# A change to a kernel

A Trainium2 kernel in raw Bass. Each change is traced through the code before it is run; then its result is given, and at the end why.

## The inputs

From the reference program:

~~~python
D_MODEL = 1024
BATCH = 1
SEQ = 1024
DEPTH = 1
D_MIX = D_MODEL
ATTN_WIDTH = D_MIX // 2
CONV_WIDTH = D_MIX - ATTN_WIDTH
DV = 128
N_ATTN_HEADS = ATTN_WIDTH // DV
DK = DV // 2
ROT_DIM = DK // 4
ROPE_THETA = 500000.0
Q_COLS = N_ATTN_HEADS * 2 * DK
K_COLS = N_ATTN_HEADS * 2 * DK
V_COLS = N_ATTN_HEADS * DV
IN_COLS = Q_COLS + K_COLS + V_COLS + 3 * CONV_WIDTH
CONV_K = 3
Q_BLOCK = 128
NORM_EPS = 1e-6
N_GROUPS = 4
EXPERTS_PER_GROUP = 8
N_EXPERTS = N_GROUPS * EXPERTS_PER_GROUP
TOP_K = 2
D_FF_EXPERT = D_MODEL // 2
MOE_BLOCK = 256
kernel_name = "hymba_diffattn_shortconv_hiermoe"
_drawn_inputs = setup_inputs
def setup_inputs(seed: int = 0) -> dict:
    key = jax.random.key(seed)
    ks = jax.random.split(key, 24)
    f32 = jnp.float32
    def nrm(k, shape, scale):
        return jax.random.normal(k, shape, f32) * scale
    def gain(k, shape):
        return 1.0 + 0.02 * jax.random.normal(k, shape, f32)
    x = jax.random.normal(ks[0], (BATCH, SEQ, D_MODEL), f32)
    offsets = jax.random.randint(ks[1], (BATCH, 1), 0, 1024, dtype=jnp.int32)
    positions = (offsets + jnp.arange(SEQ, dtype=jnp.int32)[None, :]).astype(jnp.int32)
    return {
        "x": x,
        "positions": positions,
        "attn_norm_gain": gain(ks[2], (DEPTH, D_MODEL)),
        "w_in": nrm(ks[3], (DEPTH, D_MODEL, IN_COLS), D_MODEL ** -0.5),
        "q_norm_gain": gain(ks[4], (DEPTH, DK)),
        "k_norm_gain": gain(ks[5], (DEPTH, DK)),
        "lambda_q1": nrm(ks[6], (DEPTH, DK), 0.1),
        "lambda_k1": nrm(ks[7], (DEPTH, DK), 0.1),
        "lambda_q2": nrm(ks[8], (DEPTH, DK), 0.1),
        "lambda_k2": nrm(ks[9], (DEPTH, DK), 0.1),
        "subln_gain": gain(ks[10], (DEPTH, DV)),
        "conv_w": nrm(ks[11], (DEPTH, CONV_K, CONV_WIDTH), CONV_K ** -0.5),
        "conv_out_gain": gain(ks[12], (DEPTH, CONV_WIDTH)),
        "w_out": nrm(ks[13], (DEPTH, D_MIX, D_MODEL), D_MIX ** -0.5),
        "ffn_norm_gain": gain(ks[14], (DEPTH, D_MODEL)),
        "w_group_router": nrm(ks[15], (DEPTH, D_MODEL, N_GROUPS), D_MODEL ** -0.5),
        "w_expert_router": nrm(ks[16], (DEPTH, N_GROUPS, D_MODEL, EXPERTS_PER_GROUP), D_MODEL ** -0.5),
        "w_gate": nrm(ks[17], (DEPTH, N_EXPERTS, D_MODEL, D_FF_EXPERT), D_MODEL ** -0.5),
        "w_up": nrm(ks[18], (DEPTH, N_EXPERTS, D_MODEL, D_FF_EXPERT), D_MODEL ** -0.5),
        "w_down": nrm(ks[19], (DEPTH, N_EXPERTS, D_FF_EXPERT, D_MODEL), D_FF_EXPERT ** -0.5),
    }
def setup_inputs(seed=0):
    import zlib
    import numpy as np
    out = dict(_drawn_inputs(seed))
    spreads = {}
    factors = {'q_norm_gain': 3.172,
     'k_norm_gain': 3.496,
     'lambda_q1': 2.882,
     'lambda_k2': 6.07,
     'subln_gain': 11.991,
     'conv_out_gain': 10.747,
     'ffn_norm_gain': 6.108}
    for name, (base, spread) in spreads.items():
        noise = np.random.default_rng([zlib.crc32(name.encode()), seed]).standard_normal(out[name].shape)
        drawn = base * np.exp(spread * noise) if base else spread * noise
        out[name] = __import__('jax').numpy.asarray(drawn.astype(out[name].dtype))
    for name, factor in factors.items():
        out[name] = (out[name] * factor).astype(out[name].dtype)
    return out
~~~

## The kernel

This version passes the check below. Parts that the changes do not touch are left out, as marked.

~~~python
from contextlib import ExitStack
import concourse.bass as bass
from concourse import mybir
F32 = mybir.dt.float32
F32R = mybir.dt.float32r
BF16 = mybir.dt.bfloat16
U32 = mybir.dt.uint32
I32 = mybir.dt.int32
ALU = mybir.AluOpType
ACT = mybir.ActivationFunctionType
AX = mybir.AxisListType
P = 128
# ... lines 13 to 37 left out
MASKED = -1e30
SLOTS = 96
MORE = (T - 1) // SLOTS
SPARE = (T * TOP_K - E) // SLOTS
BLOCKS = E + SPARE
NO_TOKEN = T
KB = 1024
RING = 15
HI = 4
def tile_order():
    order = []
    for e in range(E):
        order += [(e, q) for q in range(4)]
        order += [(e - 1, q) for q in (4, 5)] if e >= 1 else []
    return order + [(E - 1, q) for q in (4, 5)]
ORDER = tile_order()
PLACE = {tile: i for i, tile in enumerate(ORDER)}
class Shared:
    pass
class Order:
    def __init__(self, eng, sem):
        self.eng, self.sem, self.n, self.start, self.i, self.steps = eng, sem, 0, 0, None, 0
    def value(self, n):
        return self.start + n if self.i is None else self.i * self.steps + (self.start + n)
    def mark(self, ins):
        ins.then_inc(self.sem, 1)
        self.n += 1
        return self.n
    def wait(self, n):
        self.eng.wait_ge(self.sem, self.value(n))
    def then(self, ins):
        self.wait(self.mark(ins))
    def enter(self, i, steps):
        self.start, self.n, self.i, self.steps = self.start + self.n, 0, i, steps
    def leave(self, times):
        assert self.n == self.steps, (self.n, self.steps)
        self.start, self.n, self.i = self.start + times * self.steps, 0, None
def layer_kernel(nc, x, positions, attn_norm_gain, w_in, q_norm_gain, k_norm_gain, lambda_q1,
                 lambda_k1, lambda_q2, lambda_k2, subln_gain, conv_w, conv_out_gain, w_out,
                 ffn_norm_gain, w_group_router, w_expert_router, w_gate, w_up, w_down, out):
    ctx = ExitStack()
    with ctx:
        base = nc.sbuf_base
        slab = 207 * KB
        ctx.enter_context(nc.sbuf_tensor("slab", [P, slab], mybir.dt.uint8))
        base = -(-base // 32) * 32
        def at(name, kb, shape, dtype=F32):
            return nc.alloc_sbuf_tensor_at(name, shape, dtype, offset=base + int(kb * KB))
        ps = ctx.enter_context(nc.psum_tensor("banks", [P, 8, 512], F32))
        def sem(name):
            return ctx.enter_context(nc.semaphore(name))
        xn2_rows = nc.dram_tensor("xn2_rows", [T, D], F32, kind="Internal").ap()
# ... lines 90 to 97 stand in the diff
        sin2 = at("sin2", 2, [P, NT, ROT])
        qk_gain = at("qk_gain", 2.5, [P, 2, 2, DK])
        conv_taps = at("conv_taps", 3.5, [P, CT, 4])
        sub_gain = at("sub_gain", 3.625, [P, 1])
        neg_lam = at("neg_lam", 3.65625, [P, 1])
        neg_half = at("neg_half", 3.6875, [P, NT])
        ones_col = at("ones_col", 3.71875, [P, 1])
        eps_qk = at("eps_qk", 3.75, [P, NT])
        eps_o = at("eps_o", 3.78125, [P, 1])
        rstd_c = at("rstd_c", 4, [P, NT])
        pos_i = at("pos_i", 4.03125, [P, NT], I32)
        inv_var = at("inv_var", 4.03125, [P, NT])
        rstd_x = at("rstd_x", 4.0625, [P, NT])
        ss_x = at("ss_x", 4.09375, [P, NT])
        ang = at("ang", 4.125, [P, NT, 8])
        angc = at("angc", 4.375, [P, NT, 8])
        turns = at("turns", 4.625, [P, NT, 8])
        lam4 = at("lam4", 5, [P, 4, DK])
        lamt = at("lamt", 6, [P, DK])
        posf = at("posf", 6.25, [P, NT])
        freqs = at("freqs", 6.3125, [P, 8])
        lamd = at("lamd", 6.375, [P, 4])
        xT_hi = [at(f"xT_hi{h}", 8 + 32 * h, [P, KC, T // 2], F32R) for h in range(2)]
        xT_lo = [at(f"xT_lo{h}", 24 + 32 * h, [P, KC, T // 2], F32R) for h in range(2)]
        kvq = at("kvq", 72, [P, NT, 2048])
        kvq_r = at("kvq_r", 72, [P, NT, 2048], F32R)
        mixC = at("mixC", 136, [P, CT, T])
        x_stage = [at(f"x_stage{t}", 76 + 8 * (NT - 1 - t), [P, D]) for t in range(NT)]
        xn = [at(f"xn{b}", 72 + 8 * b, [P, D]) for b in range(2)]
        gain1_c = at("gain1_c", 3.8125, [P, KC])
        squares = at("squares", 96, [P, D])
        q_raw = at("q_raw", 152, [P, KC, 3, P])
        q_lo = at("q_lo", 152, [P, KC, 3 * P], F32R)
        q_hi = at("q_hi", 164, [P, KC, 3 * P], F32R)
        c_raw = [at(f"c_raw{b}", 176 + 4 * b, [P, KC, P]) for b in range(2)]
        c_lo = [at(f"c_lo{b}", 176 + 4 * b, [P, KC, P], F32R) for b in range(2)]
        c_hi = [at(f"c_hi{b}", 184 + 4 * b, [P, KC, P], F32R) for b in range(2)]
        c_sb = at("c_sb", 192, [P, 512])
        cu = at("cu", 194, [P, 514])
        conv_sq = at("conv_sq", 196.5, [P, T])
        bz_sq = at("bz_sq", 200.5, [P, 512])
        qk_scaled = at("qk_scaled", 202.5, [P, 4, DK])
        qk_sq = at("qk_sq", 203.5, [P, 4, DK])
        rot_a = at("rot_a", 204.5, [P, 4, ROT])
        rot_b = at("rot_b", 204.75, [P, 4, ROT])
        k_tm = [at(f"k_tm{b}", (205, 5)[b], [P, 2, 2, DK]) for b in range(2)]
        wo_hi = [at(f"wo_hi{n}", 40 - 32 * n, [P, CT, D], F32R) for n in range(2)]
        wo_lo = [at(f"wo_lo{n}", 56 - 32 * n, [P, CT, D], F32R) for n in range(2)]
        wo_raw = [at(f"wo_raw{n}", 56 - 32 * n, [P, CT, D]) for n in range(2)]
        probs = [at(f"probs{b}", 152 + 4 * b, [P, T]) for b in range(2)]
        probs1 = at("probs_m1", 160, [P, T])
        q_dup = [at(f"q_dup{b}", 1.5 + b, [P, 2, 2, DK]) for b in range(2)]
# ... lines 150 to 187 left out
        silu = at("silu", 190, [SLOTS, FF])
        y_sb = [at(f"y_sb{b}", 192 + 4 * b, [SLOTS, D]) for b in range(2)]
        table_i = at("table_i", 200, [SLOTS, BLOCKS], U32)
        table_w = at("table_w", 200.25, [SLOTS, BLOCKS])
        spare_xT = at("spare_xT", 168, [P, KC, SLOTS])
        spare_hT = at("spare_hT", 171, [P, FC, SLOTS])
        idx_spare = at("idx_spare", 200.5, [SLOTS, 1], U32)
        w_spare = at("w_spare", 200.53125, [SLOTS, 1])
        spare_n = at("spare_n", 200.5625, [P, 1], I32)
        spare_e = at("spare_e", 200.59375, [P, SPARE], I32)
        kept = [[4.0625, 5.0], [5.5, 6.5], [205.5625, 206.5]]
        hot = place(at, kept, "hot", [P, TOP_K, NT, E], BF16)
        iota_r = place(at, kept, "iota_r", [P, SLOTS])
        place_1 = place(at, kept, "place_1", [P, TOP_K, E])
        iota_f = place(at, kept, "iota_f", [P, E])
        key = place(at, kept, "key", [P, E])
        el = place(at, kept, "el", [P, E])
        cnt = place(at, kept, "cnt", [P, E])
        sum_a = place(at, kept, "sum_a", [P, E], BF16)
        weight = place(at, kept, "weight", [P, TOP_K, NT])
        slot = place(at, kept, "slot", [P, TOP_K, NT])
        tok = place(at, kept, "tok", [P, NT])
        group_max = place(at, kept, "group_max", [P, 1])
        low = place(at, kept, "low", [P, 1])
        top = place(at, kept, "top", [P, TOP_K])
        shifted_g = place(at, kept, "shifted_g", [P, GROUPS])
        outside = place(at, kept, "outside", [P, GROUPS])
        gate_sum = place(at, kept, "gate_sum", [P, NT])
        ratio_2 = place(at, kept, "ratio_2", [P, NT])
        gate_all = place(at, kept, "gate_all", [P, NT])
        gain2_c = place(at, kept, "gain2_c", [P, KC])
        iota_b = at("iota_b", 1.5, [P, SPARE])
        full = at("full", 1.625, [P, MORE])
        table_parts = sem("table_parts")
        table_summed = sem("table_summed")
        loaded = [sem(f"loaded{r}") for r in range(RING)]
        hi_ready = sem("hi_ready")
        lo_ready = sem("lo_ready")
        used = sem("used")
        def load_part(eng, e, q, buffer, done):
            if q < 4:
                rows_of = (w_gate, w_up)[q % 2][0, bass.ds(e, 1)].rearrange("a (p c) n -> p (a c) n", c=KC)
                eng.dma_start(buffer[:].rearrange("p (c n) -> p c n", c=4),
                              rows_of[:, 4 * (q // 2):4 * (q // 2) + 4, :]).then_inc(done, 16)
            else:
                rows_of = w_down[0, bass.ds(e, 1)].rearrange("a (p c) n -> p (a c) n", c=FC)
                eng.dma_start(buffer[:].rearrange("p (c n) -> p c n", c=2),
                              rows_of[:, 2 * (q - 4):2 * (q - 4) + 2, :]).then_inc(done, 16)
        def load_tile(eng, i):
            e, q = ORDER[i]
            load_part(eng, e, q, raw[i % RING], loaded[i % RING])
# ... lines 239 to 245 stand in the diff
        s.conv_w, s.conv_out_gain, s.w_out, s.ffn_norm_gain = conv_w, conv_out_gain, w_out, ffn_norm_gain
        s.w_group_router, s.w_expert_router, s.out_rows, s.xn2_rows = w_group_router, w_expert_router, out_rows, xn2_rows
        s.cos2, s.sin2, s.qk_gain, s.conv_taps, s.sub_gain = cos2, sin2, qk_gain, conv_taps, sub_gain
        s.neg_lam, s.neg_half, s.ones_col, s.eps_qk, s.eps_o = neg_lam, neg_half, ones_col, eps_qk, eps_o
        s.rstd_c, s.pos_i, s.rstd_x, s.ss_x, s.ang, s.angc = rstd_c, pos_i, rstd_x, ss_x, ang, angc
        s.turns, s.lam4, s.lamt, s.posf, s.freqs, s.lamd = turns, lam4, lamt, posf, freqs, lamd
        s.xT_hi, s.xT_lo, s.kvq, s.kvq_r, s.mixC = xT_hi, xT_lo, kvq, kvq_r, mixC
        s.x_stage, s.xn, s.gain1_c, s.squares = x_stage, xn, gain1_c, squares
        s.q_raw, s.q_lo, s.q_hi, s.c_raw, s.c_lo, s.c_hi = q_raw, q_lo, q_hi, c_raw, c_lo, c_hi
        s.c_sb, s.cu, s.conv_sq, s.bz_sq = c_sb, cu, conv_sq, bz_sq
        s.qk_scaled, s.qk_sq, s.rot_a, s.rot_b, s.k_tm = qk_scaled, qk_sq, rot_a, rot_b, k_tm
        s.wo_hi, s.wo_lo, s.wo_raw, s.probs, s.probs1, s.q_dup = wo_hi, wo_lo, wo_raw, probs, probs1, q_dup
        s.mapsT, s.qt_hi, s.qt_lo, s.ma_hi, s.ma_lo = mapsT, qt_hi, qt_lo, ma_hi, ma_lo
        s.mc_hi, s.mc_lo, s.h_sb, s.hn, s.hnT = mc_hi, mc_lo, h_sb, hn, hnT
        s.gain2, s.w_route, s.logits, s.o_sb, s.o_sq, s.inv_var = gain2, w_route, logits, o_sb, o_sq, inv_var
        s.qk_ss, s.qk_rstd, s.neg_max, s.sums, s.inv_sums = qk_ss, qk_rstd, neg_max, sums, inv_sums
        s.ratio, s.o_ss, s.o_rstd, s.h_ss, s.h_rstd = ratio, o_ss, o_rstd, h_ss, h_rstd
        s.load_tile, s.load_part = load_tile, load_part
        s.landed, s.used = landed, used
        s.at, s.in_slot, s.entry, s.places_a, s.chosen_a = at, in_slot, entry, places_a, chosen_a
        s.hot, s.place_1, s.iota_f, s.key, s.el, s.sum_a = hot, place_1, iota_f, key, el, sum_a
        s.iota_r, s.tok, s.weight, s.slot = iota_r, tok, weight, slot
        s.group_max, s.low, s.top, s.shifted_g, s.outside = group_max, low, top, shifted_g, outside
        s.gate_sum, s.ratio_2, s.gate_all, s.gain2_c = gate_sum, ratio_2, gate_all, gain2_c
        s.cnt, s.iota_b, s.full, s.rows = cnt, iota_b, full, rows
        s.hi_ready, s.w_lo, s.raw, s.w_hi, s.lo_ready = hi_ready, w_lo, raw, w_hi, lo_ready
        s.loaded, s.table_parts, s.table_summed, s.table_i = loaded, table_parts, table_summed, table_i
        s.table_w = table_w
        s.spare_n, s.spare_e, s.idx_spare = spare_n, spare_e, idx_spare
        s.w_spare, s.y_sb, s.hidT_hi, s.rT_hi, s.silu = w_spare, y_sb, hidT_hi, rT_hi, silu
        s.hidT_lo, s.rT_lo, s.hid, s.spare_xT = hidT_lo, rT_lo, hid, spare_xT
        s.spare_hT = spare_hT
        s.rows_in = [sem(f"rows_in{b}") for b in range(2)]
        x = experts(nc, sem, s)
# ... lines 280 to 286 stand in the diff
    taps_in = sem("taps_in")
    x_in = [sem(f"x_in{n}") for n in range(5)]
    qw_in = sem("qw_in")
    cw_in = [sem(f"cw_in{b}") for b in range(2)]
    wo_in = [sem(f"wo_in{n}") for n in range(2)]
    h_in = [sem(f"h_in{b}") for b in range(2)]
    gain2_in = sem("gain2_in")
    route_in = sem("route_in")
    h_stored = [sem(f"h_stored{b}") for b in range(2)]
    hn_stored = sem("hn_stored")
    consts = sem("consts")
    x_squared = sem("x_squared")
    x_rstd_ready = sem("x_rstd_ready")
    xn_ready = sem("xn_ready")
    xn_turned = sem("xn_turned")
    xhi_ready = sem("xhi_ready")
    xlo_ready = sem("xlo_ready")
    angles_ready = sem("angles_ready")
    sines_ready = sem("sines_ready")
    tables_ready = sem("tables_ready")
    lam_dots = sem("lam_dots")
    lam_exp = sem("lam_exp")
    q_hi_ready = sem("q_hi_ready")
    q_lo_ready = sem("q_lo_ready")
    c_hi_ready = sem("c_hi_ready")
    c_lo_ready = sem("c_lo_ready")
    projected = sem("projected")
    qk_squared = sem("qk_squared")
    v_copied = sem("v_copied")
    ss_ready = sem("ss_ready")
    qk_rstd_ready = sem("qk_rstd_ready")
    qk_read = sem("qk_read")
    rotated = sem("rotated")
    qk_done = sem("qk_done")
    k_turned = sem("k_turned")
    k_hi_ready = sem("k_hi_ready")
    k_ready = sem("k_ready")
    unit_done = sem("unit_done")
    c_copied = sem("c_copied")
    cu_ready = sem("cu_ready")
    bz_ready = sem("bz_ready")
    bz_squared = sem("bz_squared")
    sq_added = sem("sq_added")
    conv_summed = sem("conv_summed")
    conv_mean = sem("conv_mean")
    conv_rstd = sem("conv_rstd")
    q_doubled = sem("q_doubled")
    q_turned = sem("q_turned")
    qt_hi_ready = sem("qt_hi_ready")
    qt_ready = sem("qt_ready")
    scores = [sem(f"scores{m}") for m in range(2)]
    max_ready = [sem(f"max_ready{m}") for m in range(2)]
# ... lines 339 to 451 left out
    with nc.Block() as block:
# ... lines 453 to 544 left out
        def _(pool):
            own = Order(pool, pool_own)
            def rstd_x(t):
                pool.wait_ge(x_squared, t + 1)
                own.then(pool.tensor_scalar(s.ss_x[:, t:t + 1], s.ss_x[:, t:t + 1], 1.0 / D, EPS, ALU.mult, ALU.add))
                pool.tensor_tensor(s.rstd_x[:, t:t + 1], s.ss_x[:, t:t + 1], s.neg_half[:, t:t + 1], ALU.pow).then_inc(x_rstd_ready, 1)
            def rotate(p):
# ... lines 552 to 556 left out
                pool.wait_ge(rotated, p)
                own.mark(pool.tensor_tensor(s.rot_a[:], qk[:, :, 0:ROT],
                                            s.cos2[:, i:i + 1, :].to_broadcast([P, 4, ROT]), ALU.mult))
                own.mark(pool.tensor_tensor(s.rot_b[:, :, 0:half], qk[:, :, half:ROT],
                                            s.sin2[:, i:i + 1, 0:half].to_broadcast([P, 4, half]), ALU.mult))
                own.then(pool.tensor_tensor(s.rot_b[:, :, half:ROT], qk[:, :, 0:half],
                                            s.sin2[:, i:i + 1, half:ROT].to_broadcast([P, 4, half]), ALU.mult))
                pool.tensor_tensor(qk[:, :, 0:ROT], s.rot_a[:], s.rot_b[:], ALU.add).then_inc(rotated, 1)
            def rstd_qk(p):
                b = p % 2
                pool.wait_ge(ss_ready, p + 1)
                own.then(pool.tensor_tensor(s.qk_rstd[:, b, :], s.qk_ss[:, b, :], s.eps_qk[:, 0:4], ALU.add))
                pool.tensor_tensor(s.qk_rstd[:, b, :], s.qk_rstd[:, b, :], s.neg_half[:, 0:4], ALU.pow).then_inc(qk_rstd_ready, 1)
            def square_bz(n):
                m, _, half = unit(n)
                cols = half_cols(half)
                done = 2 * m + half + 1
                bz = s.mixC[:, m, cols]
                pool.wait_ge(bz_ready, done)
                if m == 0:
                    pool.tensor_tensor(s.conv_sq[:, cols], bz, bz, ALU.mult).then_inc(bz_squared, 1)
                else:
                    pool.wait_ge(sq_added, done - 3)
                    pool.tensor_tensor(s.bz_sq[:], bz, bz, ALU.mult).then_inc(bz_squared, 1)
                    pool.wait_ge(bz_squared, done)
                    pool.tensor_tensor(s.conv_sq[:, cols], s.conv_sq[:, cols], s.bz_sq[:], ALU.add).then_inc(sq_added, 1)
            def double_q(g):
                t, h = tile_head(g)
                if g < 2:
                    pool.wait_ge(rotated, PROJ)
                    pool.wait_ge(qk_read, PROJ)
                if g < HEADS * 2:
                    pool.wait_ge(qk_done, 2 * (NT * h + t) + 2)
                if g >= 2:
                    pool.wait_ge(q_turned, g - 1)
                pool.tensor_copy(s.q_dup[g % 2][:], q_of(t, h).unsqueeze(2).to_broadcast([P, 2, 2, DK])).then_inc(q_doubled, 1)
            def rstd_o(g):
                c = slice(g % 2, g % 2 + 1)
                pool.wait_ge(o_squared, g + 1)
                t = tile_head(g)[0]
                own.then(pool.tensor_scalar(s.o_rstd[:, c], s.o_ss[:, c], s.eps_o[:], s.inv_var[:, t:t + 1], ALU.add, ALU.mult))
                pool.tensor_tensor(s.o_rstd[:, c], s.o_rstd[:, c], s.neg_half[:, 0:1], ALU.pow).then_inc(o_rstd_ready, 1)
            def rstd_h(i):
                c = slice(i % 2, i % 2 + 1)
                pool.wait_ge(h_squared, i + 1)
                if i == NT - 1:
                    pool.wait_ge(h_squared, i + 2)
                    own.then(pool.tensor_tensor(s.h_ss[:, c], s.h_ss[:, c], s.h_ss[:, 1 - i % 2:2 - i % 2], ALU.add))
                own.then(pool.tensor_tensor(s.h_rstd[:, c], s.h_ss[:, c], s.eps_qk[:, 0:1], ALU.add))
                pool.tensor_tensor(s.h_rstd[:, c], s.h_rstd[:, c], s.neg_half[:, 0:1], ALU.pow).then_inc(h_rstd_ready, 1)
            own.mark(pool.memset(ident[:], 0.0))
# ... lines 608 to 620 stand in the diff
            pool.affine_select(out=s.before_b[:], in_=s.before_b[:], compare_op=ALU.is_gt, fill=0.0, base=0,
                               pattern=[[1, P]], channel_multiplier=-1).then_inc(consts, 1)
            own.mark(pool.memset(s.eps_o[:], EPS * DV))
            pool.memset(s.ones_col[:], 1.0).then_inc(consts, 1)
            own.then(pool.memset(s.ones_b[:], 1.0))
            rstd_x(4)
            rstd_x(5)
            for p in range(PROJ):
                rotate(p)
                rstd_qk(p)
                if p < 2:
                    rstd_x(6 + p)
                if p == PROJ - 1:
                    for g in range(4):
                        double_q(g)
                for n in units_after(p):
                    if unit(n)[1] == "b":
                        square_bz(n)
            def iota(out, pattern, base, per_partition=0):
                return pool.iota(out, pattern=pattern, base=base, channel_multiplier=per_partition,
                                 allow_small_or_imprecise_dtypes=True)
            def route_constants():
                own.then(iota(s.iota_f[:], [[1, E]], 0))
                pool.tensor_scalar(s.iota_f[:], s.iota_f[:], 1.0 / 64, None, ALU.mult).then_inc(route_consts, 1)
                for i in range(NT):
                    iota(s.tok[:, i:i + 1], [[0, 1]], TILES[i] * P - NO_TOKEN, 1).then_inc(route_consts, 1)
                iota(s.iota_r[:], [[1, SLOTS]], 0).then_inc(route_consts, 1)
                pool.wait_ge(route_in, 16 * (2 + GROUPS))
                pool.tensor_tensor(s.w_route[:], s.w_route[:], s.gain2_c[:].unsqueeze(2).to_broadcast([P, KC, GROUPS + E]),
                                   ALU.mult).then_inc(route_consts, 1)
            for g in range(SLOTS_2):
                if g == 2:
                    pool.wait_ge(conv_mean, 1)
                    pool.tensor_tensor(s.rstd_c[:], s.rstd_c[:], s.neg_half[:], ALU.pow).then_inc(conv_rstd, 1)
                if g >= 2:
                    rstd_o(g - 2)
                if 2 <= g and g + 2 < SLOTS_2:
                    double_q(g + 2)
                if turn_a_at(g) is not None:
                    rstd_h(turn_a_at(g))
                if g == 4:
                    route_constants()
            rstd_o(SLOTS_2 - 2)
            rstd_h(NT - 2)
            rstd_o(SLOTS_2 - 1)
            rstd_h(NT - 1)
            for n in range(2):
                q = slice(n * P // 2, (n + 1) * P // 2)
                hn = s.hn[:].rearrange("p c q -> p q c")[:, q, :]
                pool.wait_ge(last_scaled, n + 1)
                pool.wait_ge(gain2_in, 16)
# ... lines 672 to 923 left out
        def _(dve):
            own = Order(dve, dve_own)
            do = own.then
# ... lines 927 to 1050 left out
            def choose_group(i):
# ... lines 1052 to 1061 left out
                do(dve.tensor_scalar(s.outside[:], key[:, 0:GROUPS], low, MASKED, gt, mul))
# ... lines 1063 to 1070 left out
            def choose_second(i):
                do(dve.scalar_tensor_tensor(el[:], s.hot[:, 0, i, :], 2 * MASKED, el[:], mul, add))
# ... lines 1073 to 1083 left out
            def fill_entries(i0, i1):
                n = i1 - i0
                for k in range(TOP_K):
                    for j, values in enumerate((s.tok[:, i0:i1], s.weight[:, k, i0:i1])):
                        own.mark(dve.tensor_tensor(s.entry[k][:, i0:i1, j, :], s.hot[:, k, i0:i1, :],
# ... lines 1089 to 1100 left out
            def slots_first():
                for k in range(TOP_K):
                    own.mark(dve.tensor_tensor(s.in_slot[k][:, 0:FIRST, :], s.slot[:, k, 0:FIRST].unsqueeze(2).to_broadcast([P, FIRST, SLOTS]),
                                               s.iota_r[:].unsqueeze(1).to_broadcast([P, FIRST, SLOTS]), eq))
            def place_tile(i):
# ... lines 1106 to 1108 left out
                for k in range(TOP_K):
                    own.mark(dve.tensor_scalar(s.in_slot[k][:, i, :], s.iota_r[:], s.slot[:, k, i:i + 1], None, eq))
# ... lines 1111 to 1128 left out
            def finish_parts():
                own.wait(own.n)
# ... lines 1131 to 1139 left out
            for j in range(8):
                own.mark(dve.memset(s.freqs[:, j:j + 1], float(THETA) ** (-(2 * j) / ROT)))
# ... lines 1142 to 1180 left out
            own.mark(dve.tensor_scalar(s.sub_gain[:], s.sub_gain[:], (1.0 - LAMBDA_INIT) * DV ** 0.5, None, ALU.mult))
# ... lines 1182 to 1283 left out
            for i in range(AHEAD):
                split_lo(i)
            dve.wait_ge(route_consts, NT + 5)
            later.vector(dve)
            spare.vector(dve)
        @block.tensor
        def _(pe):
            def turn_x(t):
                a, _ = x_banks(t)
                pe.wait_ge(xn_ready, t + 1)
                if t >= 2:
                    pe.wait_ge(xlo_ready, t - 1 if t < 5 else t)
                for c in range(KC):
                    ins = pe.transpose(ps[:, a + c // 4, (c % 4) * P:(c % 4 + 1) * P], s.xn[t % 2][:, c * P:(c + 1) * P], ident[:])
                ins.then_inc(xn_turned, 1)
            def project(p):
                h, t = head_tile(p)
                hi, lo = tile_of(s.xT_hi, t), tile_of(s.xT_lo, t)
                if p < NT:
                    pe.wait_ge(xlo_ready, p + 1)
                if p >= 2:
                    pe.wait_ge(qk_read, p - 1)
                o = ps[:, p % 2, 0:3 * P]
                for c in range(KC):
                    if t == 0:
                        pe.wait_ge(q_lo_ready, KC * h + c + 1)
                    pe.matmul(o, hi[:, c, :], s.q_hi[:, c, :], start=(c == 0), stop=False)
                    pe.matmul(o, hi[:, c, :], s.q_lo[:, c, :], start=False, stop=False)
                    ins = pe.matmul(o, lo[:, c, :], s.q_hi[:, c, :], start=False, stop=(c == KC - 1))
                ins.then_inc(projected, 1)
            def multiply_unit(n, parts=(0, 1)):
                j, half = block_of(n), unit(n)[2]
                if n < 3:
                    pe.wait_ge(xlo_ready, 4 * half + 4)
                if n >= 2 and 0 in parts:
                    m, kind, h2 = unit(n - 2)
                    pe.wait_ge({"c": c_copied, "u": cu_ready, "b": bz_ready}[kind], 2 * m + h2 + 1)
                o, w_hi, w_lo = ps[:, 2 + n % 2, :], s.c_hi[j % 2], s.c_lo[j % 2]
                for c in [c for part in parts for c in range(part * KC // 2, (part + 1) * KC // 2)]:
                    pe.wait_ge(c_lo_ready, KC * j + c + 1)
                    pe.matmul(o, w_hi[:, c, :], s.xT_hi[half][:, c, :], start=(c == 0), stop=False)
                    pe.matmul(o, w_hi[:, c, :], s.xT_lo[half][:, c, :], start=False, stop=False)
                    ins = pe.matmul(o, w_lo[:, c, :], s.xT_hi[half][:, c, :], start=False, stop=(c == KC - 1))
                if 1 in parts:
                    ins.then_inc(unit_done, 1)
            def turn_k(p):
                pe.wait_ge(qk_done, 2 * p + 1)
                if p < 2:
                    pe.wait_ge(xlo_ready, 4)
                else:
                    pe.wait_ge(k_ready, p - 1)
                for m in range(2):
                    ins = pe.transpose(ps[:, 6 + p % 2, m * P:(m + 1) * P], s.k_tm[p % 2][:, m, :, :].rearrange("p e d -> p (e d)"), ident[:])
                ins.then_inc(k_turned, 1)
            def sum_conv():
                pe.wait_ge(consts, 5)
                pe.wait_ge(bz_squared, 2 * CT)
                pe.wait_ge(sq_added, 2 * CT - 2)
                pe.wait_ge(qk_read, PROJ)
                for t in range(NT):
                    ins = pe.matmul(ps[:, 1, t:t + 1], s.conv_sq[:, t * P:(t + 1) * P], s.ones_col[:], start=True, stop=True)
                ins.then_inc(conv_summed, 1)
            def turn_q(g):
                t, h = tile_head(g)
                pe.wait_ge(q_doubled, g + 1)
                if g == 0:
                    pe.wait_ge(xlo_ready, NT)
                else:
                    pe.wait_ge(qt_ready, g)
                for m in range(2):
                    ins = pe.transpose(ps[:, 5, 256 + m * P:256 + (m + 1) * P], s.q_dup[g % 2][:, m, :, :].rearrange("p e d -> p (e d)"), ident[:])
                ins.then_inc(q_turned, 1)
            def score(g, m):
                t, h = tile_head(g)
                pe.wait_ge(qt_ready, g + 1)
                if g < 2 * HEADS:
                    pe.wait_ge(k_ready, NT * h + t + 1)
                if g == 0:
                    pe.wait_ge(qk_read, PROJ - 1)
                    pe.wait_ge(bz_ready, 2 * CT - 1)
                else:
                    pe.wait_ge(exp_done[m], g)
                if g == HEADS:
                    pe.wait_ge(qk_read, PROJ)
                    pe.wait_ge(bz_ready, 2 * CT)
                    pe.wait_ge(conv_mean, 1)
                for j0 in range(0, t + 1, 4):
                    j1 = min(j0 + 4, t + 1)
                    o = ps[:, 2 * m + j0 // 4, 0:(j1 - j0) * P]
                    o3 = o.rearrange("p (j q) -> p j q", q=P)
# ... lines 1374 to 1380 stand in the diff
                t = tile_head(g)[0]
                if part == 0:
                    pe.wait_ge(mixed, g + 1)
                    if g >= 2:
                        pe.wait_ge(oT_ready, g - 1)
                    if g >= 1:
                        pe.wait_ge(mapsA_copied, g)
                        if wide_tiles(g - 1):
                            pe.wait_ge(mapsB_copied, wide_tiles(g - 1))
                    i = turn_b_at(g)
                    if i is not None:
                        pe.wait_ge(logits_copied, i + 1)
                else:
                    pe.wait_ge(mapsA_copied, g + 1)
                for j in range(4 * part, min(t + 1, 4 * part + 4)):
                    ins = pe.transpose(ps[:, 4, (j % 4) * P:(j % 4 + 1) * P], s.probs[g % 2][:, j * P:(j + 1) * P], ident[:])
                ins.then_inc(mapsB_turned if part else mapsA_turned, 1)
            def turn_o(g):
                pe.wait_ge(o_scaled, g + 1)
                if g < BEFORE_LAST:
                    pe.wait_ge(mapsA_copied, g + 2)
                    if wide_tiles(g + 1):
                        pe.wait_ge(mapsB_copied, wide_tiles(g + 1))
                if g == BEFORE_LAST:
                    pe.wait_ge(h_ready, 2 * NT - 2)
                    pe.wait_ge(hnT_copied, 2 * (NT - 2))
                pe.transpose(o_turned_at(g), s.o_sb[g % 2][:], ident[:]).then_inc(o_turned, 1)
            def weigh(g):
                t, h = tile_head(g)
                pe.wait_ge(mapsA_copied, g + 1)
                if t >= 4:
                    pe.wait_ge(mapsB_copied, wide_tiles(g))
                if g >= 1:
                    pe.wait_ge(o_scaled, g)
                pe.wait_ge(qt_ready, min(g + 3, SLOTS_2))
                for j in range(t + 1):
                    ins = pe.matmul(ps[:, 5, 0:DV], s.mapsT[:, j, :], v_of(t - j, h), start=(j == 0), stop=(j == t))
                ins.then_inc(pv_done, 1)
            def multiply_out(i, q):
                n, cols = q % 2, half_cols(q % 2)
                o = ps[:, 6 + n, :]
                if q == 0:
                    pe.wait_ge(mc_ready, i + 1)
                    if i == 0:
                        pe.wait_ge(wo_lo_ready, 4)
                        pe.wait_ge(k_ready, PROJ - 1)
                    else:
                        pe.wait_ge(h_ready, 2 * i - 1)
                if q == 1 and i == 0:
                    pe.wait_ge(k_ready, PROJ)
                if q == 1 and i >= 1:
                    pe.wait_ge(h_ready, 2 * i)
# ... lines 1433 to 1448 left out
            def turn_h(i, part):
                if i < NT - 2:
                    pe.wait_ge(h_ready, 2 * i + 2)
                    if part:
                        pe.wait_ge(hnT_copied, 2 * i + 1)
                else:
                    pe.wait_ge(h_ready, 2 * i + part + 1)
                    pe.wait_ge(exp_done[part], SLOTS_2)
                    if i == NT - 1:
                        pe.wait_ge(hnT_copied, 2 * i)
                for c in range(4):
                    ins = pe.transpose(ps[:, h_bank(i, part), c * P:(c + 1) * P], s.h_sb[i % 2][:, (4 * part + c) * P:(4 * part + c + 1) * P], ident[:])
                ins.then_inc(hn_turned, 1)
            def route_tile(i, g, parts=(0, 1)):
                if i == 0:
                    pe.wait_ge(route_consts, NT + 3)
                else:
                    pe.wait_ge(logits_copied, i)
                pe.wait_ge(hnT_copied, 2 * i + parts[-1] + 1)
                if i < NT - 2:
                    pe.wait_ge(oT_ready, g - 1)
                else:
                    pe.wait_ge(mapsA_copied, SLOTS_2)
                for c in [4 * part + c for part in parts for c in range(4)]:
                    ins = pe.matmul(ps[:, 4, 128:128 + GROUPS + E], s.hnT[:, c, :], s.w_route[:, c, :], start=(c == 0), stop=(c == KC - 1))
                if 1 in parts:
                    ins.then_inc(routed, 1)
            def count_first():
                pe.wait_ge(summed_a, 1)
                for i in range(FIRST):
                    for b in range(i + 1):
                        ins = pe.matmul(count_cols(i), s.before_b[:] if b == i else s.ones_b[:], s.chosen_a[:, b, :],
                                        start=(b == 0), stop=(b == i))
                ins.then_inc(counted, 1)
            def count_tile(i):
                pe.wait_ge(chosen, i + 1)
                o = count_cols(i)
                pe.matmul(o, s.ones_b[:], s.sum_a[:], start=True, stop=False)
                for b in range(FIRST, i):
                    for k in range(TOP_K):
                        pe.matmul(o, s.ones_b[:], s.hot[:, k, b, :], start=False, stop=False)
                for k in range(TOP_K):
                    ins = pe.matmul(o, s.before_b[:], s.hot[:, k, i, :], start=False, stop=(k == TOP_K - 1))
                ins.then_inc(counted, 1)
            def count_all():
                pe.matmul(ps[:, 1, CNT], s.ones_b[:], s.sum_a[:], start=True, stop=False)
                for b in range(FIRST, NT):
                    for k in range(TOP_K):
                        ins = pe.matmul(ps[:, 1, CNT], s.ones_b[:], s.hot[:, k, b, :], start=False, stop=(b == NT - 1 and k == TOP_K - 1))
                ins.then_inc(counted, 1)
            def sum_table(i0, i1):
                for i in range(i0, i1):
                    for k in range(TOP_K):
                        ins = pe.matmul(ps[0:SLOTS, 3, 0:2 * E], s.in_slot[k][:, i, :], s.entry[k][:, i, :, :].rearrange("p a b -> p (a b)"),
                                        start=(i == 0 and k == 0), stop=(i == NT - 1 and k == TOP_K - 1))
                if i1 == NT:
                    ins.then_inc(s.table_summed, 1)
            pe.wait_ge(consts, 3)
            for t in range(4):
                turn_x(t)
            multiply_unit(0)
            for p in range(PROJ):
                project(p)
                if p < 4:
                    turn_x(4 + p)
                if p >= 2:
                    turn_k(p - 2)
                for n in units_after(p) if p < PROJ - 1 else ():
                    multiply_unit(n)
            turn_k(PROJ - 2)
            multiply_unit(UNITS - 1, (0,))
            turn_q(0)
            multiply_unit(UNITS - 1, (1,))
            turn_k(PROJ - 1)
            turn_q(1)
            for g in range(SLOTS_2):
                score(g, 0)
                if g >= 1:
                    turn_maps(g - 1, 0)
                score(g, 1)
                if g >= 1 and tile_head(g - 1)[0] >= 4:
                    turn_maps(g - 1, 1)
                if g == SLOTS_2 - 2:
                    count_first()
                if turn_a_at(g) is not None:
                    turn_h(turn_a_at(g), 0)
                i, q = fill_at(g)
                if i is not None:
                    multiply_out(i, q)
                if g >= 2:
                    turn_o(g - 2)
                if g >= 1:
                    weigh(g - 1)
                if g == 1:
                    sum_conv()
                if g + 2 < SLOTS_2:
                    turn_q(g + 2)
                if turn_a_at(g) is not None:
                    turn_h(turn_a_at(g), 1)
                if turn_b_at(g) is not None:
                    route_tile(turn_b_at(g), g)
            multiply_out(NT - 1, 0)
            turn_maps(SLOTS_2 - 1, 0)
            turn_o(BEFORE_LAST)
            weigh(SLOTS_2 - 1)
            turn_h(NT - 2, 0)
            turn_h(NT - 2, 1)
            multiply_out(NT - 1, 1)
            turn_o(SLOTS_2 - 1)
            pe.wait_ge(counted, 1)
            count_tile(FIRST)
            route_tile(NT - 2, None)
# ... lines 1561 to 1581 left out
def place(at, rooms, name, shape, dtype=F32):
# ... lines 1583 to 1627 left out
def spare_choices(dve, do, s, x):
# ... lines 1629 to 1635 left out
    do(dve.tensor_tensor(x.beyond[:], col(flat(s.slot[:]), n, MORE), row(s.full[:], n, MORE), ALU.is_ge))
# ... lines 1637 to 1657 left out
def experts(nc, sem, s):
    ps = s.ps
# ... lines 1660 to 1760 left out
    def vector(dve):
        own = Order(dve, spare_steps)
# ... lines 1763 to 1782 left out
        for t in range(E):
            for p in range(6):
# ... lines 1785 to 1798 left out
                if p == 2 and t == SPARE_TURN:
                    spare_count(dve, own.then, s, sp_tab)
# ... lines 1801 to 1809 left out
    def tensor(pe):
        def turn_rows(e, n):
# ... lines 1812 to 1815 left out
            for c in range(KC // 2):
                ins = pe.transpose(ps[:, rows_bank(e, n), c * P:c * P + SLOTS], s.rows[e % 2][:, n * KC // 2 + c, :], s.ident[0:SLOTS, 0:SLOTS])
            ins.then_inc(rows_turned[n], 1)
        def turn_hid(e):
# ... lines 1820 to 1823 left out
            for c in range(FC):
                ins = pe.transpose(ps[:, 5, c * P:c * P + SLOTS], s.hid[e % 2][:, c, :], s.ident[0:SLOTS, 0:SLOTS])
# ... lines 1826 to 1888 left out
def spare_blocks(nc, sem, s, x):
    ps = s.ps
# ... lines 1891 to 1948 left out
    def vector(dve):
        own = Order(dve, x.steps)
        own.start = x.steps_done
        def tables():
            dve.wait_ge(x.scattered, E * 16)
            spare_places(dve, own.then, s, x)
            dve.sem_inc(spare_known, 1)
            spare_choices(dve, own.then, s, x)
            spare_parts(dve, own.then, s, x)
            dve.sem_inc(s.table_parts, 1)
            dve.wait_ge(s.table_summed, 2)
            spare_columns(dve, own.then, s, x)
# ... lines 1961 to 1978 left out
    def tensor(pe):
        def body(i):
            pe.wait_ge(spare_rows, i * 16 + 16)
            for c in range(KC):
                ins = pe.transpose(ps[:, 4 + c // 4, (c % 4) * P:(c % 4) * P + SLOTS], s.rows[0][:, c, :], s.ident[0:SLOTS, 0:SLOTS])
# ... lines 1984 to 1992 left out
            for c in range(FC):
                ins = pe.transpose(ps[:, 6, c * P:c * P + SLOTS], s.hid[0][:, c, :], s.ident[0:SLOTS, 0:SLOTS])
# ... lines 1995 to 2032 left out
~~~

## The check

Each version is built for the chip and then run in the instruction-level simulator with its race detector on. The run must end, and the outputs must be finite and agree with the reference within bounds. A version can fail by a data race, a semaphore race, a deadlock, NaN or inf, wrong values, a read of memory that it has not written, or a refusal by the build. The simulator fills memory that was never written with NaN and refuses most reads of bytes that still belong to an earlier tile.

## Change 1, to the kernel above

~~~diff
--- before.py
+++ after.py
@@ -90,8 +90,8 @@
         out_rows = out.rearrange("b t d -> (b t) d")
         x_rows = x.rearrange("b t d -> (b t) d")
         ident = at("ident", 0, [P, P])
-        ident_b = at("ident_b", 0.5, [P, P], BF16)
-        causal_b = at("causal_b", 0.75, [P, P], BF16)
+        ident_r = at("ident_r", 7.5, [P, P], F32R)
+        causal_r = at("causal_r", 0.5, [P, P], F32R)
         before_b = at("before_b", 1, [P, P], BF16)
         ones_b = at("ones_b", 1.25, [P, P], BF16)
         cos2 = at("cos2", 1.5, [P, NT, ROT])
@@ -239,7 +239,7 @@
         def landed(i):
             return 16 * (i // RING + 1)
         s = Shared()
-        s.ps, s.ident, s.ident_b, s.causal_b, s.before_b, s.ones_b = ps, ident, ident_b, causal_b, before_b, ones_b
+        s.ps, s.ident, s.ident_r, s.causal_r, s.before_b, s.ones_b = ps, ident, ident_r, causal_r, before_b, ones_b
         s.x_rows, s.positions, s.attn_norm_gain, s.w_in = x_rows, positions, attn_norm_gain, w_in
         s.q_norm_gain, s.k_norm_gain, s.subln_gain = q_norm_gain, k_norm_gain, subln_gain
         s.lambdas = (lambda_q1, lambda_k1, lambda_q2, lambda_k2)
@@ -280,7 +280,7 @@
         front(nc, sem, s, x, spare_blocks(nc, sem, s, x))
 def front(nc, sem, s, later, spare):
     ps = s.ps
-    ident, ident_b, causal_b = s.ident, s.ident_b, s.causal_b
+    ident, ident_r, causal_r = s.ident, s.ident_r, s.causal_r
     pos_in = sem("pos_in")
     gain1_in = sem("gain1_in")
     small_in = sem("small_in")
@@ -608,13 +608,13 @@
             own.then(pool.memset(s.neg_half[:], -0.5))
             pool.affine_select(out=ident[:], in_=ident[:], compare_op=ALU.not_equal, fill=1.0, base=0,
                                pattern=[[-1, P]], channel_multiplier=1).then_inc(consts, 1)
-            own.mark(pool.memset(ident_b[:], 0.0))
-            own.mark(pool.memset(causal_b[:], 0.0))
+            own.mark(pool.memset(ident_r[:].bitcast(F32), 0.0))
+            own.mark(pool.memset(causal_r[:].bitcast(F32), 0.0))
             own.mark(pool.memset(s.eps_qk[:], EPS))
             own.then(pool.memset(s.before_b[:], 1.0))
-            pool.affine_select(out=ident_b[:], in_=ident_b[:], compare_op=ALU.not_equal, fill=1.0, base=0,
+            pool.affine_select(out=ident_r[:], in_=ident_r[:], compare_op=ALU.not_equal, fill=1.0, base=0,
                                pattern=[[-1, P]], channel_multiplier=1).then_inc(consts, 1)
-            pool.affine_select(out=causal_b[:], in_=causal_b[:], compare_op=ALU.is_ge, fill=MASKED, base=0,
+            pool.affine_select(out=causal_r[:], in_=causal_r[:], compare_op=ALU.is_ge, fill=MASKED, base=0,
                                pattern=[[-1, P]], channel_multiplier=1).then_inc(consts, 1)
             for t in range(4):
                 rstd_x(t)
@@ -1374,7 +1374,7 @@
                     k = s.kvq_r[:, NT - 1 - t + j0:NT - 1 - t + j1, h * 256 + m * P:h * 256 + (m + 1) * P]
                     pe.matmul(o3, s.qt_hi[g % 2][:, m, :], k, start=True, stop=False)
                     if j0 == 0:
-                        pe.matmul(o[:, 0:P], ident_b[:], causal_b[:], start=False, stop=False, skip_group_check=True)
+                        pe.matmul(o[:, 0:P], ident_r[:], causal_r[:], start=False, stop=False, skip_group_check=True)
                     ins = pe.matmul(o3, s.qt_lo[g % 2][:, m, :], k, start=False, stop=True)
                 ins.then_inc(scores[m], 1)
             def turn_maps(g, part):
~~~

### Trace

1. The diff, hunk by hunk.
 - Tensors: `ident_b` (BF16, offset 0.5) and `causal_b` (BF16, 0.75) go. `ident_r` (F32R, offset 7.5) and `causal_r` (F32R, offset 0.5) come, both [128, 128].
 - `s.ident_b, s.causal_b` become `s.ident_r, s.causal_r`.
 - `front` unpacks the new names.
 - Pool: two memsets go through `.bitcast(F32)`, and two `affine_select` calls write the new tensors. Increments on `own` and `consts` are unchanged.
 - PE: the mask matmul in `score` takes `ident_r` and `causal_r` into `o[:, 0:P]`, PSUM banks `2 * m`, columns 0 to 127.

2. Bytes of `causal_r`. A row is 128 * 4 = 512 bytes. Offset 0.5 KiB is byte 512, so it covers 512 to 1023. `ident` covers 0 to 511. `before_b` starts at byte 1024. The new tensor takes exactly the 256 + 256 bytes of the two removed ones. No neighbour is touched at either edge.

3. Bytes of `ident_r`. Offset 7.5 KiB is byte 7680, and the row ends at 8191. `xT_hi0` starts at 8 * 1024 = 8192, so the upper edge is exact. Does a printed tensor below reach in? `k_tm1` at 5 holds 2 * 2 * 64 * 4 = 1024 bytes, 5120 to 6143. `lam4` covers the same bytes. `lamt` is 6144 to 6399, `posf` 6400 to 6431, `freqs` 6464 to 6495, and `lamd` 6528 to 6543. The `kept` room ends at 6.5, byte 6656. None reaches 7680.

4. Tensors above. `wo_hi1` is at 40 - 32 = 8 and `wo_lo1` at 24, so later reuse of the xT area also begins at 8192. `q_dup1` is at 2.5 and ends at 3.5. The placements of `qk_ss`, `w_route`, `logits` and others sit in left-out lines, so whether one of them uses 7.5 to 8 is not decided by the printed lines. No printed access enters that range.

5. Alignment. `base` is rounded to 32, and 512 and 7680 are multiples of 32. Element alignment of 4 bytes holds. The slab is already reserved to 207 KiB, and neither new tensor approaches its end.

6. First writes on Pool. `own.mark(pool.memset(ident_r[:].bitcast(F32), 0.0))` writes 128 fp32 zeros per partition, and the second memset does the same for `causal_r`. Both are followed by `own.mark` on `eps_qk` and `own.then` on `before_b`. Is the memset complete before `affine_select` reads it? `own.then` waits for the count after the last of four marks. Relative to the count n before them the values are n+1, n+2, n+3, n+4, and the wait is for n+4. All four increments are needed, so both memsets have landed.

7. Type of the final writer. Could the F32R matmul see bytes written only as F32? The later call is `pool.affine_select(out=ident_r[:], in_=ident_r[:], ...)`, whose output is the whole tensor under its F32R type. The same form covers `causal_r`. Thus every element that PE reads was last produced as F32R. The operands are in SBUF, so the rule against GpSimd in PSUM is not involved. Input and output patterns are identical, and each element replaces itself.

8. Values of `ident_r`. The affine value is partition minus column. Where it is nonzero, the zero is kept; where it is zero, 1.0 is filled. Row 0 gets 1 at column 0, row 64 at column 64, row 127 at column 127. Zero and one are exact in any rounding of F32R.

9. Values of `causal_r`. The value is again partition minus column, with `is_ge`. Row 0 keeps zero at column 0 and takes -1e30 in 1 to 127; row 64 masks 65 to 127; row 127 masks nothing. The mask is the same as before. -1e30 lies inside the fp32 exponent range, and a rounding of its mantissa leaves it about -1e30. No infinity arises.

10. Consumer order on PE. Is there a wait before the first mask matmul? The stream begins with `pe.wait_ge(consts, 3)`. The increments on Pool are `ident` first, `ident_r` second, `causal_r` third; `before_b` is fourth and `ones_col` fifth. The Trainium skill's PSUM page describes the GpSimd queue as strict FIFO, while its GPSIMD page warns that the Q7 cores do not barrier between Pool instructions. The completion increment requires all eight cores. Do the fourth and fifth increments meet the wait early? `before_b` has the same 128-column footprint and is issued behind the three. The changed operations alter their element width only and keep the instruction order; value 3 still follows the third one in the queue. This closes the wait for both new operands.

11. Lifetime. PE reads `ident_r` in every `score(g, m)`, up to `score(SLOTS_2 - 1, 1)`. No printed line writes 7680 to 8191 after Pool's setup. `causal_r` is read over the same interval, and bytes 512 to 1023 have no other printed tensor. Since PE only reads both, two reads need no mutual order.

12. The matmul itself. Stationary is `ident_r` [128, 128], moving is `causal_r` [128, 128], and output is [128, 128], 512 bytes inside one bank. Both operands have the same F32R type, so no mix of fp32 and BF16 occurs. The product is identity transposed times the mask, hence `causal[q, j]`, with q on output partitions as before.

13. Accumulation. For j0 = 0 the sequence is `qt_hi` with `start=True`, mask with `start=False`, then `qt_lo` with `start=False, stop=True`. With t = 0 the output is 128 columns; with t = 3 it is 512; with t = 7, j0 = 4 opens the other bank and receives no mask. The first matmul set written bits over columns 0 to 127, so the mask adds there. `skip_group_check=True` remains. In bank `2 * m` no second start falls between.

14. Numerics afterward. A masked score is about -1e30, where the `qt_lo` term disappears in fp32. Each row has its diagonal unmasked, so the maximum is finite and ordinary, and the exponential of a masked entry is 0. An unmasked entry gets +0 from the mask row, so precision there is unaffected.

15. Old names. Hunks three to five replace every printed use of `ident_b` and `causal_b`. Transposes use `ident` or `s.ident`, still F32 at offset 0. Printed code holds no stale reference.

16. Weighing. No certain fault follows from the printed lines. The riskiest new access is the write and long-lived read of `ident_r` at bytes 7680 to 8191. It is closed below by the `kept` room ending at byte 6656 and above by `xT_hi0` at 8192, with a residual doubt over left-out placements. A smaller doubt concerns builder acceptance of F32R on `affine_select`, on which the Trainium skill does not say. The forecast is a pass.

Verdict before the run: it passes the check (chance of passing: 73 in 100).

### Result

The version passed the check. It also gave the right result on a Trainium2 chip.

## Why change 1 passed

A near version read memory that it had not written, or went out of bounds:

~~~text
RuntimeError: Attempt to read data for sbuf tensor ident_r_50 (id: 8) accessed memory that's potentially conflicting with
  - ident_49 (line 85, 
~~~

From that version to this one:

~~~diff
--- before.py
+++ after.py
@@ -91,5 +91,5 @@
         x_rows = x.rearrange("b t d -> (b t) d")
         ident = at("ident", 0, [P, P])
-        ident_r = at("ident_r", 0, [P, P], F32R)
+        ident_r = at("ident_r", 7.5, [P, P], F32R)
         causal_r = at("causal_r", 0.5, [P, P], F32R)
         before_b = at("before_b", 1, [P, P], BF16)
@@ -609,7 +609,10 @@
             pool.affine_select(out=ident[:], in_=ident[:], compare_op=ALU.not_equal, fill=1.0, base=0,
                                pattern=[[-1, P]], channel_multiplier=1).then_inc(consts, 1)
+            own.mark(pool.memset(ident_r[:].bitcast(F32), 0.0))
             own.mark(pool.memset(causal_r[:].bitcast(F32), 0.0))
             own.mark(pool.memset(s.eps_qk[:], EPS))
             own.then(pool.memset(s.before_b[:], 1.0))
+            pool.affine_select(out=ident_r[:], in_=ident_r[:], compare_op=ALU.not_equal, fill=1.0, base=0,
+                               pattern=[[-1, P]], channel_multiplier=1).then_inc(consts, 1)
             pool.affine_select(out=causal_r[:], in_=causal_r[:], compare_op=ALU.is_ge, fill=MASKED, base=0,
                                pattern=[[-1, P]], channel_multiplier=1).then_inc(consts, 1)
@@ -1334,5 +1337,5 @@
                 ins.then_inc(k_turned, 1)
             def sum_conv():
-                pe.wait_ge(consts, 4)
+                pe.wait_ge(consts, 5)
                 pe.wait_ge(bz_squared, 2 * CT)
                 pe.wait_ge(sq_added, 2 * CT - 2)
@@ -1501,5 +1504,5 @@
                 if i1 == NT:
                     ins.then_inc(s.table_summed, 1)
-            pe.wait_ge(consts, 2)
+            pe.wait_ge(consts, 3)
             for t in range(4):
                 turn_x(t)
~~~

The easiest place to break was the new identity operand: the mask matmul reads `ident_r[:]`, so those bytes must have been written under that name. `ident_r` at 7.5 KiB covers bytes 7680 to 8191, just below `xT_hi0` at 8192. `own.mark(pool.memset(ident_r[:].bitcast(F32), 0.0))` writes it, and `affine_select(out=ident_r[:], ...)` writes it again in F32R. That select gives the second `consts` increment and `causal_r`'s gives the third, so `pe.wait_ge(consts, 3)` covers both before PE starts.

The near version placed `ident_r` at 0, on the bytes of `ident`, and had neither the memset nor the select. Its bytes were written only by `ident`'s memset and select, under another name. The message names exactly this pair: a read of `ident_r_50` potentially conflicting with `ident_49`. The deciding rule comes from the message and the stated check, which refuses most reads of bytes still belonging to another tensor, this matmul's read among them. The alias holds the exact values 0 and 1, so a chip would likely have read a correct identity there; that is not run.

The near version's waits of 2 and 4 matched its one fewer `consts` increment, so the message does not point to them.

The trace in hindsight. The forecast was right. Steps 3, 6, 7 and 10 decided it: separate bytes, memsets complete before the selects, a writer under the tensor's own name, and a wait for the third increment.

Step 15 is false: "Hunks three to five replace every printed use". The definitions are replaced in hunk one, and the assignment `s.ident_b, s.causal_b` in hunk two.

Steps 3 and 4 rested on left-out placements at 7.5 to 8 KiB. The pass, and the correct chip result, show that no harmful overlap occurred in those runs. The run also settles the doubt in step 16 about the builder accepting F32R on `affine_select`. The trace did not consider the alias that sank the near version, but its writer check in step 7 covers the same risk.

To carry over. When a kernel adds a constant under a new name and dtype, check that it has its own bytes, that an instruction writes it under that name, and that the consumer's wait count includes that writer's increment.
